# A change to a kernel

A Trainium2 kernel in Tile for eight cores. Each change is traced through the code before it is run; then its result is given, and at the end why.

## The inputs

From the reference program:

~~~python
D_MODEL = 1024
BATCH = 1
SEQ = 512
DEPTH = 1
CONV_WIDTH = D_MODEL // 2
CONV_KERNEL = 31
N_HEADS = 8
HEAD_DIM = 64
ATT_WIDTH = N_HEADS * HEAD_DIM
N_BRANCH = 2
D_FF = -(-8 * D_MODEL // (3 * 256)) * 256
IN_COLS = 2 * CONV_WIDTH + 3 * ATT_WIDTH + N_BRANCH * D_MODEL
Q_BLOCK = 128
EPS = 1e-6
FOX_HEADS = 8
FOX_WIDTH = FOX_HEADS * HEAD_DIM
DIFF_HEADS = 4
DIFF_QK_DIM = 64
DIFF_V_DIM = 2 * DIFF_QK_DIM
DIFF_WIDTH = DIFF_HEADS * DIFF_V_DIM
MIX_WIDTH = FOX_WIDTH + DIFF_WIDTH
D_FF_2 = ((8 * D_MODEL + 767) // 768) * 256
BLOCK_Q = 128
NEG_INF = -1e30
SPLIT_SIZES = (
    FOX_WIDTH,
    FOX_WIDTH,
    FOX_WIDTH,
    FOX_HEADS,
    2 * DIFF_HEADS * DIFF_QK_DIM,
    2 * DIFF_HEADS * DIFF_QK_DIM,
    DIFF_WIDTH,
)
IN_WIDTH = sum(SPLIT_SIZES)
_drawn_inputs = setup_float32
def setup_float32(seed=0):
    out = dict(first_inputs(seed))
    for name, value in second_inputs(seed + 1).items():
        if name != "x":
            out[name + "_2"] = value
    return out
def setup_float32(seed=0):
    import zlib
    import numpy as np
    out = dict(_drawn_inputs(seed))
    spreads = {}
    factors = {'pre_mix_g': 4.247,
     'post_mix_g': 4.002,
     'pre_ffn_g': 4.256,
     'post_ffn_g': 5.415,
     'conv_b': 4.513,
     'conv_ln_g': 7.31,
     'conv_ln_b': 7.859,
     'mix_norm_g_2': 4.346,
     'lambda_q1_2': 200.0,
     'lambda_k1_2': 4.554,
     'lambda_q2_2': 84.72,
     'lambda_k2_2': 23.272,
     'diff_norm_g_2': 24.225,
     'ffn_norm_g_2': 5.349,
     'final_norm_g_2': 23.182}
    for name, (base, spread) in spreads.items():
        noise = np.random.default_rng([zlib.crc32(name.encode()), seed]).standard_normal(out[name].shape)
        drawn = base * np.exp(spread * noise) if base else spread * noise
        out[name] = __import__('jax').numpy.asarray(drawn.astype(out[name].dtype))
    for name, factor in factors.items():
        out[name] = (out[name] * factor).astype(out[name].dtype)
    return out
def setup_inputs():
    return {k: jnp.asarray(v).astype(jnp.bfloat16) for k, v in setup_float32(0).items()}
~~~

## The kernel

This version passes the check below.

~~~python
import contextlib
import ml_dtypes
import numpy as np
from concourse import bass, mybir
from concourse.libnrt import PhysicalAddress, get_dma_mask_from_physical, logical_to_physical_core_id
BF = mybir.dt.bfloat16
H = mybir.dt.float16
F32 = mybir.dt.float32
A = mybir.ActivationFunctionType
OP = mybir.AluOpType
AX = mybir.AxisListType
G = [list(range(8))]
ALL = ("core_a", "core_b", "hbm")
EPS = 1e-6
NEG = -1e30
def input_shard_spec():
    return {
        "ada_w": (None, ALL, None),
        "c": (None, ALL),
        "conv_w": (None, None, ALL),
        "conv_b": (None, ALL),
        "w_ffn_out": (None, ALL, None),
        "b_forget_2": (None, ALL),
        "w_gate_2": (None, None, ALL),
        "w_up_2": (None, None, ALL),
        "w_down_2": (None, ALL, None),
    }
I32 = mybir.dt.int32
ET = mybir.EngineType
def _consts():
    b = ml_dtypes.bfloat16
    i = np.arange(128)
    up = lambda m: m.astype(np.float32)
    ident = np.eye(128, dtype=np.float32)
    ones = np.ones((128, 128), np.float32)
    negtri = -up(i[:, None] >= i[None, :])
    mask_s = np.where(i[:, None] >= i[None, :], NEG, 0.0)
    mask_q = np.where(i[None, :] > i[:, None], NEG, 0.0)
    id2 = 0.5 * up((i[:, None] % 64) == np.arange(64)[None, :])
    tri = up(i[:, None] <= i[None, :])
    cb = np.concatenate([negtri, -ones, mask_s, mask_q, tri, id2], 1).astype(b)
    t = np.arange(512, dtype=np.float64)
    kd = np.zeros((8, 2, 512), np.float16)
    for r in range(8):
        v = t * 2.0 ** (-2.0 * (r // 2 + 1))
        hi = v.astype(np.float16)
        kd[r, 0] = hi
        kd[r, 1] = v - hi.astype(np.float64)
    return ident.astype(b), cb, kd
def kernel(tc, ins, outs):
    nc = tc.nc
    out = outs[0]
    pid = nc.partition_id()
    id_np, cb_np, kd_np = _consts()
    id_d = nc.inline_tensor(id_np, name="c_id")
    cb_d = nc.inline_tensor(cb_np, name="c_cb")
    kd_d = nc.inline_tensor(kd_np, name="c_kd")
    order = {ET.PE, ET.Activation, ET.DVE, ET.Pool, ET.SP}
    with (
        tc.sbuf_pool(name="sb", bufs=1) as sb,
        tc.psum_pool(name="ps", bufs=8) as pp,
        contextlib.ExitStack() as region,
    ):
        region.enter_context(tc.manual_schedule(engines=order))
        V_, S_, P_, T_ = nc.vector, nc.scalar, nc.gpsimd, nc.tensor
        def T(name, shape, dt=BF, tag=None, bufs=1):
            return sb.tile(shape, dt, name=name, tag=tag or name, bufs=bufs)
        def bank(dt=F32):
            return pp.tile([128, 512 if dt == F32 else 1024], dt, tag="b", name="bank")
        def exch(pairs, **kw):
            with tc.collective(replica_groups=G, shared_outs=[o for o, _ in pairs], sems=len(pairs)) as cc:
                inc = [
                    cc.remote_dma_broadcast_einops(o, i, remote_sem=q, **kw) for q, (o, i) in zip(cc.sems, pairs)
                ]
                last = cc.last_trigger
                for q, n, (o, _) in zip(cc.sems, inc, pairs):
                    cc.wait_inc(q, n, acquire=[o])
            return last
        def held(dma, trigger):
            tc.add_manual_dep(
                dma.ins, trigger.ins.name,
                mybir.DependencyInfo(mybir.DependencyClass.Sync, mybir.DependencyReason.DATA), reason="send first",
            )
        def lnexp():
            S_.preload_act_table_set("natural_log_exp_and_others")
        crow = T("crow", [1, 128])
        nc.sync.dma_start(out=crow[:], in_=ins["c"][0:1, :])
        ada = T("ada", [128, 6144], tag="ada")
        S_.dma_start(out=ada[:, 0:2048], in_=ins["ada_w"][0, :, 0:2048])
        vecA = T("vecA", [64, 128])
        vecB = T("vecB", [64, 128])
        vo = {}
        def load_vecs(eng, tile, col, items):
            r0 = 0
            for name, rows in items:
                src = ins[name]
                d = tile[r0:r0 + rows, :]
                if name == "final_norm_g_2":
                    v = src[:].rearrange("(r c) -> r c", c=128)
                elif name in ("conv_ln_g", "conv_ln_b"):
                    v = src[0, :].rearrange("(r a p) -> a r p", r=8, a=4)
                    d = d.rearrange("a (r p) -> a r p", r=8)
                else:
                    v = src[0, :].rearrange("(r c) -> r c", c=128)
                eng.dma_start(out=d, in_=v)
                vo[name] = col + r0
                r0 += rows
        V_.memset(vecA[:], 0.0)
        load_vecs(nc.sync, vecA, 0, [("ada_b", 48), ("pre_mix_g", 8)])
        ident = T("ident", [128, 128])
        nc.sync.dma_start(out=ident[:], in_=id_d[:, :])
        xt = T("xt", [128, 4, 1024], tag="wo")
        xsrc = ins["x"][0].rearrange("(i p) d -> p i d", p=128)
        for i in range(4):
            (nc.sync if i % 2 else S_).dma_start(out=xt[:, i, :], in_=xsrc[:, i, :])
        w1 = T("w1", [128, 8, 320], tag="w1")
        w_in = ins["w_in"][0]
        src = w_in[:, 0:2560].rearrange("(k p) (j c) -> p k j c", p=128, j=5)
        for k in range(8):
            nc.sync.dma_start(
                out=w1[:, k, :].rearrange("p (j c) -> p j c", j=5), in_=src[:, k, :, bass.ds(pid * 64, 64)]
            )
        cwr = T("cwr", [33, 2, 64])
        P_.memset(cwr[:], 0.0)
        P_.memset(vecB[:], 0.0)
        for n, lo, hi in (("conv_w", 0, 31), ("conv_b", 32, 33)):
            src = ins[n][0] if n == "conv_w" else ins[n][0:1, :]
            P_.dma_start(out=cwr[lo:hi, :, :], in_=src.unsqueeze(1).to_broadcast([hi - lo, 2, 64]))
        load_vecs(P_, vecB, 64, [
            ("post_mix_g", 8), ("pre_ffn_g", 8), ("post_ffn_g", 8), ("mix_norm_g_2", 8), ("ffn_norm_g_2", 8),
            ("conv_ln_g", 4), ("conv_ln_b", 4), ("diff_norm_g_2", 1), ("final_norm_g_2", 8),
        ])
        wg1 = T("wg1", [128, 8, 256])
        cb = T("cb", [128, 704])
        nc.sync.dma_start(out=cb[:], in_=cb_d[:, :])
        for k in range(2):
            nc.sync.dma_start(
                out=wg1[:, 4 * k:4 * k + 4, :],
                in_=w_in[512 * k:512 * k + 512, 2560:4608].rearrange("(k p) c -> p k c", p=128)[
                    :, :, bass.ds(pid * 256, 256)
                ],
            )
        negtri, negones, mask_s, mask_q, tri = [cb[:, 128 * j:128 * j + 128] for j in range(5)]
        id2 = cb[:, 640:704]
        xs_tok = T("xs_tok", [64, 1024])
        nc.sync.dma_start(out=xs_tok[:], in_=ins["x"][0, bass.ds(pid * 64, 64), :])
        def rows(dst, src):
            for h in range(2):
                nc.sync.dma_start(out=dst[:, 512 * h:512 * h + 512], in_=src[:, 512 * h:512 * h + 512])
        wco = T("wco", [128, 4, 1024])
        wao = T("wao", [128, 4, 1024])
        for t, n in ((wco, "w_conv_out"), (wao, "w_att_out")):
            for a in range(4):
                nc.sync.dma_start(
                    out=t[:, a, :], in_=ins[n][0].rearrange("(r a p) c -> a r p c", r=8, a=4)[a]
                )
        for j in range(4):
            lo = 2048 + 1024 * j
            nc.sync.dma_start(out=ada[:, lo:lo + 1024], in_=ins["ada_w"][0, :, lo:lo + 1024])
        wo = T("wo", [128, 8, 1024], tag="wo")
        def load_wo(ks):
            return [nc.sync.dma_start(out=wo[:, k, :], in_=ins["w_o"][0, 128 * k:128 * k + 128, :]) for k in ks]
        load_wo(range(4))
        o1024 = T("o1024", [128, 128])
        o512 = T("o512", [128, 128])
        o128 = T("o128", [128, 128])
        ones = T("ones", [128, 128])
        zer = T("zer", [128, 512])
        V_.memset(zer[:], 0.0)
        V_.memset(ones[:], 1.0)
        epst = T("epst", [128, 1], F32)
        def warm(n, p=None):
            p = bank() if p is None else p
            for _ in range(n):
                T_.matmul(p[:], lhsT=zer[:, 0:128], rhs=zer[:], start=True, stop=True)
        warm(5)
        V_.memset(epst[:], EPS)
        V_.memset(o1024[:], 1.0 / 1024)
        V_.memset(o512[:], 1.0 / 512)
        V_.memset(o128[:], 1.0 / 128)
        lnexp()
        def rsqrt(dst, src, scale=1.0, bias=None):
            p = dst.shape[0]
            tmp = T("lnt", [128, 256], F32)
            t = tmp[0:p, 0:dst.shape[1]]
            S_.activation(out=t, in_=src, func=A.Ln, scale=scale, bias=epst[0:p, :] if bias is None else bias)
            S_.activation(out=dst, in_=t, func=A.Exp, scale=-0.5)
        U = T("U", [128, 560], H)
        P_.memset(U[:], 0.0)
        idh = T("idh", [128, 128], H)
        vT = T("vT", [128, 128], F32)
        pc_ = bank()
        T_.matmul(pc_[:, 0:1], lhsT=crow[:], rhs=ones[0:1, 0:1], start=True, stop=True)
        warm(4)
        def V(name, n):
            return vT[:, vo[name]:vo[name] + n]
        ce = T("ce", [128, 2], F32)
        cact = T("cact", [128, 2])
        V_.tensor_scalar(out=ce[:, 0:1], in0=pc_[:, 0:1], scalar1=-1.0, scalar2=80.0, op0=OP.mult, op1=OP.min)
        S_.activation(out=ce[:, 0:1], in_=ce[:, 0:1], func=A.Exp)
        V_.tensor_scalar(out=ce[:, 0:1], in0=ce[:, 0:1], scalar1=1.0, scalar2=None, op0=OP.add)
        V_.reciprocal(ce[:, 0:1], ce[:, 0:1])
        V_.tensor_tensor(out=ce[:, 1:2], in0=ce[:, 0:1], in1=pc_[:, 0:1], op=OP.mult)
        V_.tensor_copy(cact[:, 0:1], ce[:, 1:2])
        V_.tensor_tensor(out=cact[:, 1:2], in0=ce[:, 1:2], in1=cact[:, 0:1], op=OP.subtract)
        modp = T("modp", [128, 48], F32)
        modr = [T("modr0", [128, 8, 16], F32), T("modr1", [128, 8, 32], F32)]
        mod = T("mod", [128, 48], F32)
        def ada_mm(n, lo, hi):
            p = bank()
            for m in range(lo, hi):
                T_.matmul(p[:, 2 * m:2 * m + 2], lhsT=ada[:, m * 128:(m + 1) * 128], rhs=cact[:], start=True, stop=True)
            return p
        def ada_send(n, lo, hi, p):
            V_.tensor_reduce(
                out=modp[:, lo:hi], in_=p[:, 2 * lo:2 * hi].rearrange("p (f t) -> p f t", t=2), axis=AX.X, op=OP.add
            )
            exch([(modr[n][:], modp[:, lo:hi])], repeat="R p f -> S p R f")
        def ada_fin(n, lo, hi):
            V_.tensor_reduce(
                out=mod[:, lo:hi], in_=modr[n][:].rearrange("p r f -> p f r"), axis=AX.X, op=OP.add
            )
            V_.tensor_tensor(out=mod[:, lo:hi], in0=mod[:, lo:hi], in1=V("ada_b", 48)[:, lo:hi], op=OP.add)
        sh1, sc1, ga1, sh2, sc2, ga2 = [mod[:, 8 * j:8 * j + 8] for j in range(6)]
        ss = T("ss", [128, 4, 2], F32)
        st = T("st", [128, 4], F32)
        rs = T("rs", [128, 4], F32)
        junk = T("junk", [128, 1024], tag="snd", bufs=4)
        dg = [T("dg%d" % i, [128, 128], H) for i in range(4)]
        def x_stat(i):
            S_.activation(out=junk[:, 0:512], in_=xt[:, i, 0:512], func=A.Square, accum_out=ss[:, i, 0:1])
            V_.tensor_tensor_reduce(
                out=junk[:, 512:1024], in0=xt[:, i, 512:1024], in1=xt[:, i, 512:1024], scale=1.0, scalar=0.0,
                op0=OP.mult, op1=OP.add, accum_out=ss[:, i, 1:2],
            )
            V_.tensor_tensor(out=st[:, i:i + 1], in0=ss[:, i, 0:1], in1=ss[:, i, 1:2], op=OP.add)
        def x_fin(i):
            rsqrt(rs[:, i:i + 1], st[:, i:i + 1], scale=1.0 / 1024)
            V_.tensor_scalar(out=dg[i][:], in0=idh[:], scalar1=rs[:, i:i + 1], scalar2=None, op0=OP.mult)
            for ft in range(8):
                T_.matmul(
                    px[ft][:, i * 128:(i + 1) * 128], lhsT=xt[:, i, ft * 128:(ft + 1) * 128], rhs=dg[i][:],
                    start=True, stop=True,
                )
        x_stat(0)
        ada_send(0, 0, 16, ada_mm(0, 0, 16))
        warm(4)
        pva = bank(BF)
        T_.transpose(pva[:, 64:128], vecA[:], ident[0:64, 0:64])
        V_.tensor_copy(vT[:, 0:64], pva[:, 64:128])
        px = [bank() for _ in range(8)]
        x_stat(1)
        V_.tensor_copy(idh[:], ident[:])
        warm(5, px[7])
        x_fin(0)
        x_stat(2)
        x_fin(1)
        x_stat(3)
        ada_fin(0, 0, 16)
        x_fin(2)
        x_fin(3)
        g1 = T("g1", [128, 8], F32)
        V_.scalar_tensor_tensor(out=g1[:], in0=sc1, scalar=1.0, in1=V("pre_mix_g", 8), op0=OP.add, op1=OP.mult)
        hT = T("hT", [128, 8, 512], H, tag="h8", bufs=3)
        for ft in range(8):
            if ft % 2:
                S_.activation(
                    out=hT[:, ft, :], in_=px[ft][:], func=A.Identity, scale=g1[:, ft:ft + 1], bias=sh1[:, ft:ft + 1]
                )
            else:
                V_.tensor_scalar(
                    out=hT[:, ft, :], in0=px[ft][:], scalar1=g1[:, ft:ft + 1], scalar2=sh1[:, ft:ft + 1],
                    op0=OP.mult, op1=OP.add,
                )
        S_.preload_act_table_set("exp_and_others")
        pu, pqk = bank(), bank()
        cwT = T("cwT", [128, 34], F32)
        pcw = bank(BF)
        T_.transpose(pcw[:, 0:33], cwr[:].rearrange("p a b -> p (a b)"), ident[0:33, 0:33])
        V_.tensor_copy(cwT[:, 0:33], pcw[:, 0:33])
        wdg = T("wdg", [128, 8, 2, 64])
        P_.memset(wdg[64:128, 7, 1, :], 0.0)
        for h in range(2):
            for g in range(2):
                n = 8 - (h and g)
                P_.tensor_tensor(
                    out=wdg[64 * h:64 * h + 64, 0:n, g, :],
                    in0=id2[64 * h:64 * h + 64, :].unsqueeze(1).to_broadcast([64, n, 64]),
                    in1=cwT[64 * h:64 * h + 64, 16 * g + h:16 * g + h + 2 * n - 1:2].unsqueeze(2).to_broadcast(
                        [64, n, 64]
                    ),
                    op=OP.mult,
                )
        for k in range(8):
            for p, lo in ((pu, 0), (pqk, 128)):
                T_.matmul(p[:], lhsT=w1[:, k, lo:lo + 128], rhs=hT[:, k, :], start=(k == 0), stop=(k == 7))
        qT = T("qT", [64, 512], H)
        kT = T("kT", [64, 512], H)
        sg = T("sg", [64, 512], H)
        V_.tensor_copy(kT[:], pqk[64:128, :])
        S_.activation(out=sg[:], in_=pu[64:128, :], func=A.Tanh, scale=0.5)
        S_.activation(out=qT[:], in_=pqk[0:64, :], func=A.Copy, scale=0.125)
        S_.preload_act_table(A.Softplus)
        V_.scalar_tensor_tensor(out=U[0:64, 30:542], in0=sg[:], scalar=1.0, in1=pu[0:64, :], op0=OP.add, op1=OP.mult)
        V_.tensor_copy(U[64:128, 29:541], U[0:64, 30:542])
        pvv = bank()
        for j in range(4):
            for k in range(8):
                T_.matmul(
                    pvv[:, j * 64:(j + 1) * 64], lhsT=hT[:, k, j * 128:(j + 1) * 128], rhs=w1[:, k, 256:320],
                    start=(k == 0), stop=(k == 7),
                )
        zb = [None] * 4
        sp = [T("sp%d" % j, [128, 512], tag="sp", bufs=8) for j in range(4)]
        at = [T("at%d" % j, [128, 512], H, tag="sp", bufs=8) for j in range(4)]
        spl = [T("spl%d" % j, [128, 512], tag="rc", bufs=4) for j in range(4)]
        for j in (3, 2, 1, 0):
            zb[j] = bank()
            c0 = 128 * j
            T_.matmul(zb[j][:, c0:512], lhsT=kT[:, c0:c0 + 128], rhs=qT[:, c0:512], start=True, stop=False)
            T_.matmul(zb[j][:, c0:c0 + 128], lhsT=ident[:], rhs=mask_s, start=False, stop=True)
            sf32 = T("sf%d" % j, [128, 512], F32, tag="snd", bufs=4)
            S_.activation(out=sf32[:, c0:512], in_=zb[j][:, c0:512], func=A.Softplus)
            V_.tensor_copy(sp[j][:, c0:512], sf32[:, c0:512])
            V_.tensor_tensor(out=spl[j][:, c0:512], in0=sf32[:, c0:512], in1=sp[j][:, c0:512], op=OP.subtract)
        S_.preload_act_table_set("exp_and_others")
        pc, pc2 = bank(), pvv
        for m in range(8):
            lw = wdg[:, m, :, :].rearrange("p a b -> p (a b)")
            T_.matmul(pc[:], lhsT=lw, rhs=U[:, 2 * m:2 * m + 512], start=(m == 0), stop=(m == 7))
            T_.matmul(pc2[:, 256:272], lhsT=lw, rhs=U[:, 2 * m + 512:2 * m + 528], start=(m == 0), stop=(m == 7))
        vv = T("vv", [128, 4, 64], H)
        V_.tensor_copy(vv[:].rearrange("p a b -> p (a b)"), pvv[:, 0:256])
        su_ = T("su_", [64, 8, 64], H)
        cvb = T("cvb", [64, 512], F32, tag="snd", bufs=4)
        S_.activation(out=cvb[:, 0:496], in_=pc[64:128, 16:512], func=A.Identity, bias=cwT[64:128, 32:33])
        S_.activation(out=cvb[:, 496:512], in_=pc2[64:128, 256:272], func=A.Identity, bias=cwT[64:128, 32:33])
        V_.tensor_tensor(
            out=su_[:].rearrange("p s t -> p (s t)"), in0=pc[0:64, :], in1=cvb[:], op=OP.add
        )
        ru = T("ru", [128, 4, 64], H)
        tr = exch([(ru[:], su_[:])], rearrange="R (a p) S f -> S (R p) a f", sizes={"a": 4})
        held(load_wo(range(4, 8))[0], tr)
        pxs = bank(BF)
        T_.transpose(pxs[:, 512:576], vecB[:], ident[0:64, 0:64])
        for ft in range(8):
            T_.transpose(pxs[:, ft * 64:ft * 64 + 64], xs_tok[:, ft * 128:(ft + 1) * 128], ident[0:64, 0:64])
        V_.tensor_copy(vT[:, 64:128], pxs[:, 512:576])
        hl = T("hl", [128, 8], F32)
        V_.tensor_scalar(out=hl[:, 0:8], in0=vT[:, vo["conv_ln_g"]:vo["conv_ln_g"] + 8], scalar1=0.5, scalar2=None, op0=OP.mult)
        def mean_of(p, src, w, nk):
            for k in range(nk):
                T_.matmul(p, lhsT=w[:], rhs=src[:, k, :], start=(k == 0), stop=(k == nk - 1))
        for j in (3, 2, 1, 0):
            for i in range(3, j - 1, -1):
                for l, h in enumerate((spl, sp)):
                    T_.matmul(
                        zb[j][:, 128 * i:512], lhsT=negtri if i == j else negones, rhs=h[i][:, 128 * i:512],
                        start=False, stop=(i == j and l == 1), skip_group_check=True,
                    )
            S_.activation(out=at[j][:, 128 * j:512], in_=zb[j][:, 128 * j:512], func=A.Exp)
        sgate = [T("sgate%d" % j, [128, 8, 64], H) for j in range(2)]
        rgate = [T("rgate%d" % j, [128, 8, 64], H) for j in range(2)]
        def gate_mm(p, j, ks):
            for k in ks:
                T_.matmul(
                    p[:], lhsT=wg1[:, k, j * 128:(j + 1) * 128], rhs=hT[:, k, :], start=(k == 0), stop=(k == 7)
                )
        def gate_out(p, j):
            S_.activation(out=sgate[j][:], in_=p[:].rearrange("p (s t) -> p s t", s=8), func=A.Tanh, scale=0.5)
        pg0, pg1 = bank(), bank()
        pm = bank()
        mean_of(pm[:, 0:64], ru, o512, 4)
        uc = T("uc", [128, 4, 64], F32)
        V_.tensor_tensor(
            out=uc[:], in0=ru[:], in1=pm[:, 0:64].unsqueeze(1).to_broadcast([128, 4, 64]), op=OP.subtract
        )
        usq = T("usq", [128, 4, 64])
        S_.activation(out=usq[:], in_=uc[:], func=A.Square)
        gate_mm(pg0, 0, range(4))
        pm2 = pm
        mean_of(pm2[:, 64:128], usq, o512, 4)
        nx = T("nx", [128, 64], F32)
        ny = T("ny", [128, 64], I32)
        nt = T("nt", [128, 64], F32)
        nyf = ny[:].bitcast(F32)
        V_.tensor_scalar(out=nx[:], in0=pm2[:, 64:128], scalar1=EPS, scalar2=None, op0=OP.add)
        V_.tensor_scalar(
            out=ny[:], in0=nx[:].bitcast(I32), scalar1=-0.5, scalar2=1597463007.0, op0=OP.mult, op1=OP.add
        )
        for _ in range(2):
            V_.tensor_tensor(out=nt[:], in0=nyf, in1=nyf, op=OP.mult)
            V_.scalar_tensor_tensor(out=nt[:], in0=nt[:], scalar=-0.5, in1=nx[:], op0=OP.mult, op1=OP.mult)
            V_.scalar_tensor_tensor(out=nyf, in0=nt[:], scalar=1.5, in1=nyf, op0=OP.add, op1=OP.mult)
        V_.tensor_tensor(out=uc[:], in0=uc[:], in1=nyf.unsqueeze(1).to_broadcast([128, 4, 64]), op=OP.mult)
        po = bank()
        for j in range(4):
            T_.matmul(
                po[0:64, 128 * j:512], lhsT=vv[:, j, :], rhs=at[j][:, 128 * j:512], start=(j == 0), stop=(j == 3)
            )
        so = T("so", [64, 8, 64], H)
        S_.activation(out=so[:].rearrange("p s t -> p (s t)"), in_=po[0:64, :], func=A.Copy)
        ro = T("ro", [128, 4, 64], H)
        exch([(ro[:], so[:])], rearrange="R (a p) S f -> S (R p) a f", sizes={"a": 4})
        xs = T("xs", [128, 8, 64], F32)
        S_.activation(out=xs[:].rearrange("p a b -> p (a b)"), in_=pxs[:, 0:512], func=A.Copy)
        gate_mm(pg0, 0, range(4, 8))
        gate_out(pg0, 0)
        wh = T("wh", [128, 4, 64], F32)
        th = T("th", [128, 4, 64], F32)
        us = T("us", [128, 4, 64], H)
        for a in range(4):
            V_.tensor_scalar(
                out=wh[:, a, :], in0=uc[:, a, :], scalar1=hl[:, a:a + 1], scalar2=hl[:, 4 + a:5 + a],
                op0=OP.mult, op1=OP.add,
            )
            S_.activation(
                out=th[:, a, :], in_=uc[:, a, :], func=A.Tanh, scale=hl[:, a:a + 1], bias=hl[:, 4 + a:5 + a]
            )
        gate_mm(pg1, 1, range(8))
        gate_out(pg1, 1)
        tr = exch(
            [(rgate[j][:], sgate[j][:]) for j in range(2)],
            rearrange="R P S F -> S P R F",
        )
        wf = T("wf", [128, 8, 2, 352])
        fsrc = ins["w_ffn_in"][0].rearrange("(k p) (j c) -> p k j c", p=128, j=2)
        for k in range(8):
            d = nc.sync.dma_start(out=wf[:, k, :, :], in_=fsrc[:, k, :, bass.ds(pid * 352, 352)])
            if k == 0:
                held(d, tr)
        wd = T("wd", [128, 3, 1024], tag="wd")
        for m, q in enumerate((128, 128, 96)):
            rows(wd[0:q, m, :], ins["w_ffn_out"][0, 128 * m:128 * m + q, :])
        lnexp()
        V_.scalar_tensor_tensor(out=us[:], in0=th[:], scalar=1.0, in1=wh[:], op0=OP.add, op1=OP.mult)
        def shard_mm(ps, w, src, nk):
            for m in range(8):
                w0 = 64 * (m % (8 // len(ps)))
                for k in range(nk):
                    T_.matmul(
                        ps[m * len(ps) // 8][:, w0:w0 + 64], lhsT=w[:, k, m * 128:(m + 1) * 128], rhs=src(k),
                        start=(k == 0), stop=(k == nk - 1),
                    )
        pcv, pa = bank(), bank()
        shard_mm([pa], wao, lambda k: ro[:, k, :], 4)
        shard_mm([pcv], wco, lambda k: us[:, k, :], 4)
        pad = ada_mm(1, 16, 48)
        m1 = T("m1", [128, 8, 64], H, tag="snd", bufs=4)
        m2 = T("m2", [128, 8, 64], H, tag="snd", bufs=4)
        mg = T("mg", [128, 8, 64], H)
        v3 = lambda p: p[:].rearrange("p (m t) -> p m t", m=8)
        pj = lambda p, j: p[:].rearrange("p (r j t) -> p r j t", r=4, j=2)[:, :, j, :]
        for m, r0, p in ((m1, 4, pa), (m2, 0, pcv)):
            for j in range(2):
                g = rgate[j][:, r0:r0 + 4]
                V_.scalar_tensor_tensor(
                    out=m[:, j:8:2, :], in0=g, scalar=1.0, in1=pj(p, j), op0=OP.add, op1=OP.mult
                )
        V_.tensor_tensor(out=mg[:], in0=m1[:], in1=m2[:], op=OP.add)
        ada_send(1, 16, 48, pad)
        py = [bank(), bank()]
        shard_mm(py, wo, lambda k: mg[:, k, :], 8)
        ada_fin(1, 16, 48)
        gg1 = T("gg1", [128, 8], F32)
        V_.scalar_tensor_tensor(out=gg1[:], in0=ga1, scalar=0.5, in1=V("post_mix_g", 8), op0=OP.mult, op1=OP.mult)
        gg2 = T("gg2", [128, 8], F32)
        V_.tensor_tensor(out=gg2[:], in0=ga2, in1=V("post_ffn_g", 8), op=OP.mult)
        g2 = T("g2", [128, 8], F32)
        V_.scalar_tensor_tensor(out=g2[:], in0=sc2, scalar=1.0, in1=V("pre_ffn_g", 8), op0=OP.add, op1=OP.mult)
        sh2h = T("sh2h", [128, 8], H)
        V_.tensor_copy(sh2h[:], sh2)
        cnt = [0]
        sent = []
        HALF = (slice(0, 4), slice(4, 8))
        def yv(ps, h):
            return ps[h][:, 0:256].rearrange("p (m t) -> p m t", m=4)
        def rstd_of(parts, half=1.0, w0=7):
            cnt[0] += 1
            n = cnt[0]
            sq = T("sq%d" % n, [128, 8, 64], tag="sq", bufs=2)
            for src, z in zip(parts, HALF):
                S_.activation(out=sq[:, z, :], in_=src, func=A.Square, scale=half)
            p = bank()
            warm(1)
            mean_of(p[:, 0:64], sq, o1024, 8)
            warm(w0)
            r = T("rr%d" % n, [128, 64], H, tag="rr", bufs=2)
            rsqrt(r[:], p[:, 0:64])
            return r[:].unsqueeze(1)
        def bc(v):
            return v.unsqueeze(2).to_broadcast([128, v.shape[1], 64])
        def residual(ps, gg, xin, name, half=1.0):
            xo = T(name, [128, 8, 64], F32, tag="xres", bufs=4)
            if gg is None:
                for h, z in enumerate(HALF):
                    V_.tensor_tensor(out=xo[:, z, :], in0=yv(ps, h), in1=xin[:, z, :], op=OP.add)
                return xo
            yg = T(name + "g", [128, 8, 64], H, tag="yg")
            r = rstd_of([yv(ps, 0), yv(ps, 1)], half)
            for h, z in enumerate(HALF):
                V_.tensor_tensor(out=yg[:, z, :], in0=yv(ps, h), in1=bc(gg[:, z]), op=OP.mult)
            for z in HALF:
                V_.tensor_tensor(out=yg[:, z, :], in0=yg[:, z, :], in1=r.to_broadcast([128, 4, 64]), op=OP.mult)
                V_.tensor_tensor(out=xo[:, z, :], in0=yg[:, z, :], in1=xin[:, z, :], op=OP.add)
            return xo
        def norm_gather(xin, g, name, sh=None):
            cuts = ((0, 2), (2, 4), (4, 8))
            hs = [T(name + "h%d" % q, [128, hi - lo, 64], H, tag="hsh%d" % q, bufs=2) for q, (lo, hi) in enumerate(cuts)]
            ha = T(name, [128, 8, 512], H, tag="h8", bufs=3)
            xg = T(name + "x", [128, 8, 64], H, tag="yg")
            r = rstd_of([xin[:, z, :] for z in HALF], 1.0, 9)
            for z in HALF:
                V_.tensor_tensor(out=xg[:, z, :], in0=xin[:, z, :], in1=bc(g[:, z]), op=OP.mult)
            for q, (lo, hi) in enumerate(cuts):
                V_.tensor_tensor(
                    out=hs[q][:], in0=xg[:, lo:hi, :], in1=r.to_broadcast([128, hi - lo, 64]), op=OP.mult
                )
                if sh is not None:
                    V_.tensor_tensor(out=hs[q][:], in0=hs[q][:], in1=bc(sh[:, lo:hi]), op=OP.add)
            sent[:] = [exch([(ha[:, lo:hi, :], hs[q][:]) for q, (lo, hi) in enumerate(cuts)], repeat="R p k t -> S p k (R t)")]
            return ha
        MS = (128, 128, 96)
        def ffn(ha, wi, wdn, name):
            pg = [bank() for _ in range(6)]
            def up(m, j, k):
                T_.matmul(
                    pg[2 * m + j][0:MS[m], :], lhsT=wi[:, k, j, 128 * m:128 * m + MS[m]], rhs=ha[:, k, :],
                    start=(k == 0), stop=(k == 7),
                )
            for k in range(4):
                for m in range(3):
                    for j in range(2):
                        up(m, j, k)
            S_.preload_act_table(A.Silu)
            z = [T(name + "z%d" % m, [128, 512], H, tag="z%d" % m) for m in range(3)]
            for m in range(3):
                q = MS[m]
                for j in range(2):
                    for k in range(4, 8):
                        up(m, j, k)
                zs = T(name + "zs%d" % m, [128, 512], H, tag="zs", bufs=2)
                S_.activation(out=zs[0:q, :], in_=pg[2 * m][0:q, :], func=A.Silu)
                V_.tensor_tensor(out=z[m][0:q, :], in0=pg[2 * m + 1][0:q, :], in1=zs[0:q, :], op=OP.mult)
            lnexp()
            cuts = ((0, 2), (2, 4), (4, 6), (6, 7), (7, 8))
            snd = [
                T(name + "snd%d" % q, [128, 8, hi - lo, 64], H, tag="snd" if q < 4 else "snd4", bufs=4 if q < 4 else 1)
                for q, (lo, hi) in enumerate(cuts)
            ]
            rcv = [
                T(name + "rcv%d" % q, [128, 8, 64 * (hi - lo)], H, tag="rc" if q < 4 else "rc4", bufs=4 if q < 4 else 1)
                for q, (lo, hi) in enumerate(cuts)
            ]
            def down(p, ft, m):
                q = MS[m]
                T_.matmul(
                    p[:], lhsT=wdn[0:q, m, 128 * ft:128 * ft + 128], rhs=z[m][0:q, :], start=(m == 0), stop=(m == 2)
                )
            pd = [bank(), bank()]
            for m in range(3):
                for h in range(2):
                    down(pd[h], h, m)
            for ft in range(2, 8):
                pd.append(bank())
                for m in range(3):
                    down(pd[ft], ft, m)
            for ft in range(8):
                c, (lo, _) = [(c, z_) for c, z_ in enumerate(cuts) if z_[0] <= ft < z_[1]][0]
                if ft % 2 == 0:
                    S_.activation(out=snd[c][:, :, ft - lo, :], in_=v3(pd[ft]), func=A.Copy)
                else:
                    V_.tensor_copy(snd[c][:, :, ft - lo, :], v3(pd[ft]))
            sent[:] = [exch(
                [(rcv[c][:], snd[c][:].rearrange("p s f t -> p s (f t)")) for c in range(5)],
                rearrange="R P S F -> S P R F",
            )]
            ps = [bank(), bank()]
            for c, (lo, hi) in enumerate(cuts):
                w0 = 64 * (lo % 4)
                for r in range(8):
                    T_.matmul(
                        ps[lo // 4][:, w0:w0 + 64 * (hi - lo)], lhsT=ident[:], rhs=rcv[c][:, r, :],
                        start=(r == 0), stop=(r == 7),
                    )
            return ps
        x1 = residual(py, gg1[:], xs, "x1", 0.5)
        h2a = norm_gather(x1, g2[:], "h2a", sh2h[:])
        w2 = T("w2", [128, 8, 449], tag="w1")
        w_in2 = ins["w_in_2"][0].rearrange("(k p) c -> p k c", p=128)
        fj = w_in2[:, :, 0:1536].rearrange("p k (j c) -> p k j c", j=3)
        dj = w_in2[:, :, 1544:2568].rearrange("p k (j c) -> p k j c", j=2)
        for k in range(8):
            d = nc.sync.dma_start(
                out=w2[:, k, 0:192].rearrange("p (j c) -> p j c", j=3), in_=fj[:, k, :, bass.ds(pid * 64, 64)]
            )
            if k == 0:
                held(d, sent[0])
            nc.sync.dma_start(
                out=w2[:, k, 321:449].rearrange("p (j c) -> p j c", j=2), in_=dj[:, k, :, bass.ds(pid * 64, 64)]
            )
        nc.sync.dma_start(out=w2[:, :, 192:193], in_=w_in2[:, :, 1536:1544][:, :, bass.ds(pid, 1)])
        nc.sync.dma_start(
            out=w2[:, :, 193:321], in_=w_in2[:, :, 2568:3080][:, :, bass.ds((pid // 2) * 128, 128)]
        )
        wo2 = T("wo2", [128, 8, 1024])
        def load_wo2(ks):
            fox = ins["w_out_2"][0, 0:512, :].rearrange("(r a p) c -> a r p c", r=8, a=4)
            return [
                nc.sync.dma_start(
                    out=wo2[:, k, :], in_=fox[k] if k < 4 else ins["w_out_2"][0, 128 * k:128 * k + 128, :]
                )
                for k in ks
            ]
        load_wo2(range(4, 7))
        lamv = T("lamv", [1, 4, 64])
        for j, n in enumerate(("lambda_q1_2", "lambda_k1_2", "lambda_q2_2", "lambda_k2_2")):
            P_.dma_start(out=lamv[:, j, :], in_=ins[n][0:1, :])
        bfr = T("bfr", [128, 1])
        P_.dma_start(out=bfr[:], in_=ins["b_forget_2"][0:1, 0:1].to_broadcast([128, 1]))
        kaf = T("kaf", [66, 512], H)
        qaf = T("qaf", [66, 512], H)
        kad = T("kad", [66, 512], H)
        qad = T("qad", [66, 512], H)
        P_.dma_start(out=kad[64:66, :], in_=kd_d[bass.ds(pid, 1), :, :].rearrange("o a b -> (o a) b"))
        P_.memset(qaf[64:66, :], 1.0)
        P_.memset(qad[64:66, :], 1.0)
        cf = T("cf", [1, 128], F32)
        P_.memset(cf[:], 1.0)
        py = ffn(h2a, wf, wd, "f1")
        held(load_wo2((7, 0, 1, 2, 3))[0], sent[0])
        lp = T("lp", [1, 2, 64], F32)
        V_.tensor_tensor(out=lp[:], in0=lamv[:, 0:4:2, :], in1=lamv[:, 1:4:2, :], op=OP.mult)
        le = T("le", [1, 2], F32)
        V_.tensor_reduce(out=le[:], in_=lp[:], axis=AX.X, op=OP.add)
        S_.activation(out=le[:], in_=le[:], func=A.Exp)
        lam = T("lam", [1, 2], F32)
        V_.scalar_tensor_tensor(
            out=lam[:, 0:1], in0=le[:, 0:1], scalar=0.2, in1=le[:, 1:2], op0=OP.add, op1=OP.subtract
        )
        lsc = T("lsc", [1, 4], F32)
        V_.tensor_scalar(out=lam[:, 1:2], in0=lam[:, 0:1], scalar1=-1.0, scalar2=None, op0=OP.mult)
        V_.scalar_tensor_tensor(
            out=lsc[:, 0:1], in0=lam[:, 0:1], scalar=1.0, in1=lam[:, 1:2], op0=OP.max, op1=OP.max
        )
        V_.reciprocal(lsc[:, 0:1], lsc[:, 0:1])
        V_.tensor_tensor(out=lsc[:, 1:2], in0=lsc[:, 0:1], in1=lam[:, 0:1], op=OP.mult)
        V_.scalar_tensor_tensor(
            out=lsc[:, 2:3], in0=lsc[:, 0:1], scalar=EPS, in1=lsc[:, 0:1], op0=OP.mult, op1=OP.mult
        )
        nbf = T("nbf", [128, 1], F32)
        V_.tensor_scalar(out=nbf[:], in0=bfr[:], scalar1=-1.0, scalar2=None, op0=OP.mult)
        x2 = residual(py, gg2[:], x1, "x2")
        h3a = norm_gather(x2, V("mix_norm_g_2", 8), "h3a")
        wf2 = T("wf2", [128, 8, 2, 352], tag="ada")
        for k in range(8):
            for j, n in enumerate(("w_gate_2", "w_up_2")):
                d = nc.sync.dma_start(out=wf2[:, k, j, :], in_=ins[n][0, 128 * k:128 * k + 128, :])
                if k == j == 0:
                    held(d, sent[0])
        wd2 = T("wd2", [128, 3, 1024], tag="wd")
        for m, q in enumerate((128, 128, 96)):
            nc.sync.dma_start(out=wd2[0:q, m, :], in_=ins["w_down_2"][0, 128 * m:128 * m + q, :])
        tokw = lambda k, j: h3a[:, k, 128 * j:128 * j + 128]
        B = [bank() for _ in range(8)]
        pl = B[0]
        T_.matmul(pl[:, 0:3], lhsT=cf[:], rhs=lsc[:, 0:3], start=True, stop=True)
        lsb = T("lsb", [128, 3], F32)
        V_.tensor_copy(lsb[:], pl[:, 0:3])
        dgn = T("dgn", [128, 1], F32)
        V_.tensor_scalar(out=dgn[:], in0=V("diff_norm_g_2", 1), scalar1=0.8, scalar2=None, op0=OP.mult)
        pqd, pqf, pvv = B[1:3], B[3], B[4:6]
        def qk_mm(p, lo, ks, t0=0, t1=512):
            for k in ks:
                T_.matmul(
                    p[:, 0:t1 - t0], lhsT=w2[:, k, lo:lo + 128], rhs=h3a[:, k, t0:t1], start=(k == 0), stop=(k == 7)
                )
        def v_mm(j):
            c = 193 * (j % 2)
            for k in range(8):
                T_.matmul(
                    pvv[j // 2][:, c:c + 193], lhsT=tokw(k, j), rhs=w2[:, k, 128:321], start=(k == 0), stop=(k == 7)
                )
        qs = 0.125
        qk_mm(pqd[0], 321, range(4), 0, 256)
        qk_mm(pqd[1], 321, range(4), 256, 512)
        qk_mm(pqf, 0, range(4))
        qk_mm(pqd[0], 321, range(4, 8), 0, 256)
        qk_mm(pqd[1], 321, range(4, 8), 256, 512)
        S_.activation(out=qad[0:64, 0:256], in_=pqd[0][0:64, 0:256], func=A.Copy, scale=qs)
        V_.tensor_copy(kad[0:64, 256:512], pqd[1][64:128, 0:256])
        S_.activation(out=qad[0:64, 256:512], in_=pqd[1][0:64, 0:256], func=A.Copy, scale=qs)
        V_.tensor_copy(kad[0:64, 0:256], pqd[0][64:128, 0:256])
        class Head:
            def __init__(self, q, k, name):
                self.q, self.k = q, k
                self.nm = T(name + "nm", [128, 4], F32)
                self.l = T(name + "l", [128, 4], F32)
                self.e = [T(name + "e%d" % i, [128, 512], H, tag="sp", bufs=8) for i in range(4)]
                self.d = T(name + "d", [128, 4, 128], H)
                self.t = [T(name + "t%d" % i, [128, 512], H, tag="rc" if i < 2 else "snd", bufs=4) for i in range(4)]
            def rows(self, i, p):
                n = 128 * (i + 1)
                T_.matmul(p[:, 0:n], lhsT=self.q[:, 128 * i:n], rhs=self.k[:, 0:n], start=True, stop=False)
                T_.matmul(p[:, 128 * i:n], lhsT=ident[:], rhs=mask_q, start=False, stop=True)
                z = slice(i, i + 1)
                V_.tensor_reduce(out=self.nm[:, z], in_=p[:, 0:n], axis=AX.X, op=OP.max, negate=True)
                S_.activation(
                    out=self.e[i][:, 0:n], in_=p[:, 0:n], func=A.Exp, bias=self.nm[:, z], accum_out=self.l[:, z]
                )
            def inv(self, i0, i1):
                z = slice(i0, i1)
                V_.reciprocal(self.l[:, z], self.l[:, z])
                for i in range(i0, i1):
                    V_.tensor_scalar(
                        out=self.d[:, i, :], in0=idh[:], scalar1=self.l[:, i:i + 1], scalar2=None, op0=OP.mult
                    )
            def cols(self, i, p, act):
                n = 128 * (i + 1)
                for j in range(i + 1):
                    z = slice(128 * j, 128 * j + 128)
                    T_.matmul(p[:, z], lhsT=self.e[i][:, z], rhs=self.d[:, i, :], start=True, stop=True)
                if act:
                    S_.activation(out=self.t[i][:, 0:n], in_=p[:, 0:n], func=A.Copy)
                else:
                    V_.tensor_copy(self.t[i][:, 0:n], p[:, 0:n])
            def pv(self, po, w, i, c):
                for j in range(i + 1):
                    T_.matmul(
                        po[:, c:c + 128], lhsT=w(j), rhs=self.t[i][:, 128 * j:128 * j + 128],
                        start=(j == 0), stop=(j == i),
                    )
        hd = Head(qad, kad, "d")
        hf = Head(qaf, kaf, "f")
        pv4 = [p[:, 0:386].rearrange("p (j c) -> p j c", j=2) for p in pvv]
        fy = T("fy", [128, 4], F32)
        fa = T("fa", [128, 4], F32)
        va = T("va", [128, 4, 64], H)
        dv = T("dv", [128, 4, 128], H)
        HB = (slice(0, 2), slice(2, 4))
        def fy_of(h):
            V_.tensor_scalar(
                out=fy[:, HB[h]], in0=pv4[h][:, :, 64], scalar1=-1.0, scalar2=nbf[:, 0:1], op0=OP.mult, op1=OP.add
            )
        v_mm(0)
        v_mm(1)
        fy_of(0)
        S_.activation(out=dv[:, HB[0], :], in_=pv4[0][:, :, 65:193], func=A.Copy)
        hd.rows(0, B[0])
        S_.activation(out=va[:, HB[0], :], in_=pv4[0][:, :, 0:64], func=A.Copy)
        hd.rows(1, B[1])
        v_mm(2)
        hd.rows(2, B[2])
        v_mm(3)
        fy_of(1)
        V_.scalar_tensor_tensor(out=fa[:], in0=fy[:], scalar=-1.0, in1=fy[:], op0=OP.mult, op1=OP.min)
        S_.activation(out=fa[:], in_=fa[:], func=A.Exp)
        S_.activation(out=fa[:], in_=fa[:], func=A.Ln, bias=1.0)
        hd.rows(3, B[6])
        fs = T("fs", [128, 4], F32)
        V_.scalar_tensor_tensor(out=fs[:], in0=fy[:], scalar=0.0, in1=fa[:], op0=OP.max, op1=OP.add)
        fh = T("fh", [128, 2, 4], H)
        V_.tensor_copy(fh[:, 0, :], fs[:])
        V_.tensor_tensor(out=fh[:, 1, :], in0=fs[:], in1=fh[:, 0, :], op=OP.subtract)
        qk_mm(pqf, 0, range(4, 8))
        S_.activation(out=qaf[0:64, :], in_=pqf[0:64, :], func=A.Copy, scale=qs)
        hd.inv(0, 3)
        pcs = B[7]
        for j in range(4):
            for h in range(2):
                T_.matmul(
                    pcs[:, j:4], lhsT=ones[:] if j else tri, rhs=fh[:, h, 0:4 - j],
                    start=(j == h == 0), stop=(j == 3 and h == 1),
                )
        warm(1, B[4])
        hd.cols(0, B[0], True)
        hd.cols(1, B[1], True)
        warm(1, B[4])
        cs2 = T("cs2", [128, 4, 2], H)
        V_.tensor_copy(cs2[:, :, 0], pcs[:, 0:4])
        V_.tensor_tensor(out=cs2[:, :, 1], in0=pcs[:, 0:4], in1=cs2[:, :, 0], op=OP.subtract)
        hd.inv(3, 4)
        for j in range(4):
            T_.matmul(pcs[64:66, 128 * j:128 * j + 128], lhsT=cs2[:, j, :], rhs=idh[:], start=True, stop=True)
        V_.tensor_copy(kaf[0:64, :], pqf[64:128, :])
        S_.activation(out=kaf[64:66, :], in_=pcs[64:66, :], func=A.Copy)
        hd.cols(2, B[2], False)
        hd.cols(3, B[6], True)
        warm(1, B[4])
        S_.activation(out=dv[:, HB[1], :], in_=pv4[1][:, :, 65:193], func=A.Copy)
        S_.activation(out=va[:, HB[1], :], in_=pv4[1][:, :, 0:64], func=A.Copy)
        hf.rows(0, B[0])
        hf.rows(1, B[1])
        hf.rows(2, B[3])
        hf.inv(0, 2)
        dvj = lambda j: dv[:, j, :]
        pod = [B[7], B[2]]
        for i in range(3):
            hd.pv(pod[0], dvj, i, 128 * i)
        sd = T("sd", [128, 8, 64], H)
        sd2 = sd[:].rearrange("p s t -> p (s t)")
        rd = T("rd", [128, 8, 64], H)
        hd.pv(pod[1], dvj, 3, 0)
        S_.activation(out=sd2[:, 0:384], in_=pod[0][:, 0:384], func=A.Copy)
        S_.activation(out=sd2[:, 384:512], in_=pod[1][:, 0:128], func=A.Copy)
        exch([(rd[:], sd[:])], rearrange="R P S F -> S P R F")
        hf.rows(3, B[4])
        hf.inv(2, 3)
        hf.cols(0, B[6], True)
        hf.cols(1, B[5], False)
        warm(1, B[7])
        hf.inv(3, 4)
        hf.cols(2, B[0], True)
        hf.cols(3, B[1], False)
        pof = [B[3], B[4]]
        vaj = lambda j: va[:, j, :]
        sf = T("sf", [64, 8, 64], H)
        sf2 = sf[:].rearrange("p s t -> p (s t)")
        for i in range(3):
            hf.pv(pof[0][0:64], vaj, i, 128 * i)
        hf.pv(pof[1][0:64], vaj, 3, 0)
        dt_ = T("dt_", [128, 4, 64], F32, tag="th")
        do_ = T("do_", [128, 4, 64], F32, tag="wh")
        V_.tensor_scalar(out=dt_[:], in0=rd[:, 1:8:2, :], scalar1=lsb[:, 1:2], scalar2=None, op0=OP.mult)
        V_.scalar_tensor_tensor(
            out=do_[:], in0=rd[:, 0:8:2, :], scalar=lsb[:, 0:1], in1=dt_[:], op0=OP.mult, op1=OP.subtract
        )
        S_.activation(out=sf2[:, 0:384], in_=pof[0][0:64, 0:384], func=A.Copy)
        V_.tensor_copy(sf2[:, 384:512], pof[1][0:64, 0:128])
        dsq = T("dsq", [128, 256])
        S_.activation(out=dsq[:], in_=do_[:].rearrange("p a b -> p (a b)"), func=A.Square)
        rf = T("rf", [128, 4, 64], H)
        exch([(rf[:], sf[:])], rearrange="R (a p) S f -> S (R p) a f", sizes={"a": 4})
        pds = bank()
        T_.matmul(pds[:, 0:256], lhsT=o128[:], rhs=dsq[:], start=True, stop=True)
        warm(3)
        dr = T("dr", [128, 256], F32)
        rsqrt(dr[:], pds[:, 0:256], bias=lsb[:, 2:3])
        dn = T("dn", [128, 4, 64], H)
        V_.scalar_tensor_tensor(
            out=dn[:].rearrange("p a b -> p (a b)"), in0=do_[:].rearrange("p a b -> p (a b)"), scalar=dgn[:, 0:1],
            in1=dr[:], op0=OP.mult, op1=OP.mult,
        )
        py = [bank(), bank()]
        shard_mm(py, wo2, lambda k: rf[:, k, :] if k < 4 else dn[:, k - 4, :], 8)
        x3 = residual(py, None, x2, "x3")
        h4a = norm_gather(x3, V("ffn_norm_g_2", 8), "h4a")
        py = ffn(h4a, wf2, wd2, "f2")
        x4 = residual(py, None, x3, "x4")
        sq = T("sq9", [128, 8, 64], tag="sq", bufs=2)
        for z in HALF:
            S_.activation(out=sq[:, z, :], in_=x4[:, z, :], func=A.Square)
        xg = T("x5g", [128, 8, 64], H, tag="yg")
        for z in HALF:
            V_.tensor_tensor(out=xg[:, z, :], in0=x4[:, z, :], in1=bc(V("final_norm_g_2", 8)[:, z]), op=OP.mult)
        prc = bank()
        for h in range(2):
            for k in range(8):
                T_.matmul(
                    prc[64 * h:64 * h + 64, 0:1], lhsT=sq[:, k, :], rhs=o1024[:, 0:1], start=(k == 0), stop=(k == 7)
                )
        rc = T("rc_", [128, 1], F32)
        rsqrt(rc[:], prc[:, 0:1])
        ot = T("ot", [128, 512])
        oa = T("oa", [128, 4, 1024], tag="ada")
        pts = [bank(H) for q in range(2)]
        for q in range(2):
            for h in range(2):
                for k in range(2):
                    T_.transpose(pts[q][64 * h:64 * h + 64, 128 * k:128 * k + 128], xg[:, 4 * h + 2 * q + k, :], idh[:])
        V_.tensor_scalar(out=ot[:, 0:256], in0=pts[0][:, 0:256], scalar1=rc[:, 0:1], scalar2=None, op0=OP.mult)
        S_.activation(out=ot[:, 256:512], in_=pts[1][:, 0:256], func=A.Copy, scale=rc[:, 0:1])
        with tc.collective(replica_groups=G, shared_outs=[oa[:]], sems=4) as cc:
            for arm in tc.SwitchCoreId([ET.Pool], n=256):
                phys = [logical_to_physical_core_id(lg, arm.node_id_4 & 1) for lg in range(128)]
                me = phys.index(arm.pa.phys)
                chip = phys[me - me % 8:me - me % 8 + 8]
                masks = [get_dma_mask_from_physical(c, chip[0]) for c in chip]
                to = PhysicalAddress.from_phys(chip[0])
                r = me % 8
                row = 64 * (r % 2)
                for c in range(4):
                    h, q = c // 2, c % 2
                    cc.remote_dma(
                        oa[row:row + 64, r // 2, 256 * c:256 * c + 256], ot[64 * h:64 * h + 64, 256 * q:256 * q + 256],
                        remote_sem=cc.sems[c], pid=to.pnc, routing_id=to.rid, dma_engine_mask=masks[r],
                    )
                if r == 0:
                    for c in range(4):
                        cc.wait_inc(
                            cc.sems[c], sum(m.bit_count() for m in masks), acquire=[oa[:, :, 256 * c:256 * c + 256]]
                        )
        with tc.If(pid == 0):
            od = out[0].rearrange("(s p) c -> p s c", p=128)
            for c in range(4):
                z = slice(256 * c, 256 * c + 256)
                (S_ if c % 2 else nc.sync).dma_start(out=od[:, :, z], in_=oa[:, :, z])
~~~

## The check

Each version is built for the chip and then run in the instruction-level simulator with its race detector on. The run must end, and the outputs must be finite and agree with the reference within bounds. A version can fail by a data race, a semaphore race, a deadlock, NaN or inf, wrong values, a read of memory that it has not written, or a refusal by the build. The simulator fills memory that was never written with NaN and refuses most reads of bytes that still belong to an earlier tile. Tile gives a tile its slot at its first write; tiles of one tag take their slots in the order in which the code first writes them, while other ready work may be reordered; a deadlock over slots is found when the kernel is built. The race detector takes semaphore waits and drains, with what follows from them, as order. Queue order serves between TensorE's matmuls and transposes, except in the row-tile case below; on another engine it does not order a compute instruction's write after an earlier compute instruction's read, whatever the distance. It also counts as data races, when nothing orders them, two engines on one PSUM bank and 32-partition quadrant, reads included; two matmuls from different row tiles of one tiling mode into one bank and quadrant; and two Pool instructions in which different Q7 cores both read or both write the same 16 partitions, the cores being counted from each operand's start partition. A wait on an engine's compute instruction covers its earlier compute instructions. Most reads of SBUF or PSUM bytes last written under another tensor's name are refused, padding included.

## Change 1, to the kernel above

~~~diff
--- before.py
+++ after.py
@@ -699,12 +699,14 @@
                 self.e = [T(name + "e%d" % i, [128, 512], H, tag="sp", bufs=8) for i in range(4)]
                 self.d = T(name + "d", [128, 4, 128], H)
                 self.t = [T(name + "t%d" % i, [128, 512], H, tag="rc" if i < 2 else "snd", bufs=4) for i in range(4)]
-            def rows(self, i, p):
+            def rows(self, i, p, first=()):
                 n = 128 * (i + 1)
                 T_.matmul(p[:, 0:n], lhsT=self.q[:, 128 * i:n], rhs=self.k[:, 0:n], start=True, stop=False)
                 T_.matmul(p[:, 128 * i:n], lhsT=ident[:], rhs=mask_q, start=False, stop=True)
                 z = slice(i, i + 1)
                 V_.tensor_reduce(out=self.nm[:, z], in_=p[:, 0:n], axis=AX.X, op=OP.max, negate=True)
+                for o, src in first:
+                    S_.activation(out=o, in_=src, func=A.Copy)
                 S_.activation(
                     out=self.e[i][:, 0:n], in_=p[:, 0:n], func=A.Exp, bias=self.nm[:, z], accum_out=self.l[:, z]
                 )
@@ -715,15 +717,20 @@
                     V_.tensor_scalar(
                         out=self.d[:, i, :], in0=idh[:], scalar1=self.l[:, i:i + 1], scalar2=None, op0=OP.mult
                     )
-            def cols(self, i, p, act):
-                n = 128 * (i + 1)
-                for j in range(i + 1):
-                    z = slice(128 * j, 128 * j + 128)
-                    T_.matmul(p[:, z], lhsT=self.e[i][:, z], rhs=self.d[:, i, :], start=True, stop=True)
-                if act:
-                    S_.activation(out=self.t[i][:, 0:n], in_=p[:, 0:n], func=A.Copy)
-                else:
-                    V_.tensor_copy(self.t[i][:, 0:n], p[:, 0:n])
+            def cols(self, i, ps, act):
+                m = (i + 1) // len(ps)
+                for h, (p, on_act) in enumerate(zip(ps, act)):
+                    z0 = 128 * m * h
+                    for j in range(m):
+                        z = slice(z0 + 128 * j, z0 + 128 * j + 128)
+                        T_.matmul(
+                            p[:, 128 * j:128 * j + 128], lhsT=self.e[i][:, z], rhs=self.d[:, i, :], start=True, stop=True
+                        )
+                    o = self.t[i][:, z0:z0 + 128 * m]
+                    if on_act:
+                        S_.activation(out=o, in_=p[:, 0:128 * m], func=A.Copy)
+                    else:
+                        V_.tensor_copy(o, p[:, 0:128 * m])
             def pv(self, po, w, i, c):
                 for j in range(i + 1):
                     T_.matmul(
@@ -773,8 +780,8 @@
                     start=(j == h == 0), stop=(j == 3 and h == 1),
                 )
         warm(1, B[4])
-        hd.cols(0, B[0], True)
-        hd.cols(1, B[1], True)
+        hd.cols(0, [B[0]], (True,))
+        hd.cols(1, [B[1]], (True,))
         warm(1, B[4])
         cs2 = T("cs2", [128, 4, 2], H)
         V_.tensor_copy(cs2[:, :, 0], pcs[:, 0:4])
@@ -784,34 +791,35 @@
             T_.matmul(pcs[64:66, 128 * j:128 * j + 128], lhsT=cs2[:, j, :], rhs=idh[:], start=True, stop=True)
         V_.tensor_copy(kaf[0:64, :], pqf[64:128, :])
         S_.activation(out=kaf[64:66, :], in_=pcs[64:66, :], func=A.Copy)
-        hd.cols(2, B[2], False)
-        hd.cols(3, B[6], True)
+        hd.cols(2, [B[2]], (False,))
+        hd.cols(3, [B[6]], (True,))
         warm(1, B[4])
         S_.activation(out=dv[:, HB[1], :], in_=pv4[1][:, :, 65:193], func=A.Copy)
         S_.activation(out=va[:, HB[1], :], in_=pv4[1][:, :, 0:64], func=A.Copy)
         hf.rows(0, B[0])
         hf.rows(1, B[1])
         hf.rows(2, B[3])
-        hf.inv(0, 2)
-        dvj = lambda j: dv[:, j, :]
-        pod = [B[7], B[2]]
-        for i in range(3):
-            hd.pv(pod[0], dvj, i, 128 * i)
         sd = T("sd", [128, 8, 64], H)
         sd2 = sd[:].rearrange("p s t -> p (s t)")
         rd = T("rd", [128, 8, 64], H)
+        dvj = lambda j: dv[:, j, :]
+        pod = [B[7], B[2]]
+        hd.pv(pod[0], dvj, 0, 0)
+        hd.pv(pod[0], dvj, 1, 128)
+        hd.pv(pod[0], dvj, 2, 256)
+        hf.rows(3, B[4], [(sd2[:, 0:384], pod[0][:, 0:384])])
         hd.pv(pod[1], dvj, 3, 0)
-        S_.activation(out=sd2[:, 0:384], in_=pod[0][:, 0:384], func=A.Copy)
         S_.activation(out=sd2[:, 384:512], in_=pod[1][:, 0:128], func=A.Copy)
         exch([(rd[:], sd[:])], rearrange="R P S F -> S P R F")
-        hf.rows(3, B[4])
+        warm(1, B[5])
+        hf.inv(0, 2)
         hf.inv(2, 3)
-        hf.cols(0, B[6], True)
-        hf.cols(1, B[5], False)
-        warm(1, B[7])
+        hf.cols(0, [B[6]], (True,))
+        hf.cols(1, [B[5]], (False,))
         hf.inv(3, 4)
-        hf.cols(2, B[0], True)
-        hf.cols(3, B[1], False)
+        hf.cols(2, [B[0]], (True,))
+        hf.cols(3, [B[1], B[7]], (False, True))
+        warm(2, B[2])
         pof = [B[3], B[4]]
         vaj = lambda j: va[:, j, :]
         sf = T("sf", [64, 8, 64], H)
@@ -833,7 +841,7 @@
         exch([(rf[:], sf[:])], rearrange="R (a p) S f -> S (R p) a f", sizes={"a": 4})
         pds = bank()
         T_.matmul(pds[:, 0:256], lhsT=o128[:], rhs=dsq[:], start=True, stop=True)
-        warm(3)
+        warm(2)
         dr = T("dr", [128, 256], F32)
         rsqrt(dr[:], pds[:, 0:256], bias=lsb[:, 2:3])
         dn = T("dn", [128, 4, 64], H)
~~~

### Trace

1. The diff, hunk by hunk.
 - `rows` gains `first`, a list of ScalarE copies placed between the VectorE max and the ScalarE Exp.
 - `cols` takes lists of banks and engine flags, and divides its 128-column blocks among them.
 - `hd.cols(0)` and `hd.cols(1)` get one-element lists with banks B[0] and B[1].
 - `hd.cols(2)` and `hd.cols(3)` likewise, with B[2] and B[6]. `sd`, `sd2` and `rd` are defined earlier. `hf.rows(3, B[4], ...)` moves before `hd.pv(pod[1], ...)` and the `rd` exchange, and carries the copy of `pod[0]` into `sd2[:, 0:384]`.
 - `hf.inv(0, 2)` moves behind that exchange. `warm(1, B[5])` is new, `warm(1, B[7])` goes, `hf.cols(3)` uses B[1] and B[7], and `warm(2, B[2])` is new.
 - The `warm(3)` beside `pds` becomes `warm(2)`.

2. `cols` indices. For i=0 with one bank, m=1 and z0=0: block 0 goes to p[:, 0:128] and t[0][:, 0:128]. For i=2 with one bank, m=3: blocks 0, 1, 2 go to columns 0:384, as before. For i=3 with [B[1], B[7]], m=2. At h=0, e[3] columns 0:128 and 128:256 go to B[1] 0:256, and VectorE copies them to t[3][:, 0:256]. At h=1, z0=256: e[3] columns 256:384 and 384:512 go to B[7] 0:256, and ScalarE copies them to t[3][:, 256:512]. All 512 columns are covered once. `hf.pv(..., 3, 0)` reads j=0..3 as t[3][:, 128j:128j+128], every byte of which was written under that name. The indexing agrees.

3. Do the two evacuating engines collide in PSUM? The pages of the Trainium skill on PSUM call two engines on one bank and quadrant an error, even for reads. Here VectorE reads B[1] and ScalarE reads B[7], two live tiles in different banks. Each read depends on the PE writes to its own tile, which Tile orders with a semaphore. No shared bank remains.

4. Is B[7] free for `hf.cols(3)`? Its history is pcs sums, then pcs[64:66] read by ScalarE into kaf[64:66], then pod[0] matmuls to 0:384, then the ScalarE copy in `first`, then cols(3). Each reuse is an access to the same named tile, so the PE write waits for the copy into sd2. The cs2 reads on VectorE also precede pod[0] as tracked reads. Column 0:256 is then written with `start=True, stop=True` for each block, so no old sum enters. The removed `warm(1, B[7])` only overwrote the bank with zeros, and nothing read them.

5. Does `first` read what it should? At `hf.rows(3, B[4], [(sd2[:, 0:384], pod[0][:, 0:384])])`, `hd.pv` has been traced for i=0,1,2 at c=0,128,256, writing 0:384 in full. Groups: i=0 closes with j=0, i=1 closes with j=1, and i=2 closes with j=2, one after another. The later `start=True` clears bits over the bank, but the earlier groups are complete and the data stays. PE queue order also places rows(3) matmuls in B[4], another bank. The copy is ScalarE from fp32 PSUM to a float16 SBUF tile, a legal operand pair.

6. Could the new engine order lock? PE order is rows 0, 1, 2; pv 0, 1, 2; rows 3; pv 3; warm B[5]; cols. ScalarE order is Exp 0, 1, 2; copy of pod[0]; Exp 3; copy of pod[1]. The pod[0] copy needs pv 0, 1 and 2, which need hd.t[0], hd.t[1] and hd.t[2]; their copies were issued earlier on ScalarE and VectorE. Exp 3 needs the max on VectorE, which needs only rows 3 on PE. pv 3 needs hd.t[3], copied earlier from B[6], and B[2] released by the earlier VectorE copy of cols(2). No later instruction is awaited, so no cycle forms.

7. `hf.inv(0, 2)` moved. It inverts l[:, 0:2] and fills d[:, 0:2]; its first reader is `hf.cols(0, [B[6]], (True,))`, still after it. `hf.inv(2, 3)` precedes cols(2), and `hf.inv(3, 4)` precedes cols(3). Exp 3 writes l[:, 3:4] through `accum_out`, disjoint from l[:, 0:3], and inv(3, 4) waits on it. Each column is inverted once.

8. B[4] earlier in time. Its content was v_mm(0) and v_mm(1); readers were fy_of(0), dv HB[0] and va HB[0], followed by dummy warms. All precede rows(3) in the code. After Exp 3 reads it, pof[1] writes partitions 0:64 as before, with the wait on that read.

9. New dummies. `warm(1, B[5])` overwrites pvv[1], whose last readers are fy_of(1) and the ScalarE copies of dv and va HB[1], all issued earlier and tracked. cols(1) rewrites B[5] 0:256 before its copy. Would `warm(2, B[2])` destroy pod[1]? Its one reader, the copy to sd2[:, 384:512], stands earlier, so the matmul waits; nothing reads B[2] as this tile again. The source `zer` was filled at the start.

10. Exchange of `sd`. Both writes, 0:384 and 384:512, precede `exch([(rd[:], sd[:])], ...)`, and together make 8×64 columns. rd's readers dt_ and do_ still follow. The order of the exchanges on every core is unchanged.

11. Tags. First writes still run d e0..e3 then f e0..e3 on "sp" (8 slots), and t0, t1 on "rc", t2, t3 on "snd", d before f. hf.t[3] is now written by two engines. Its slot's earlier users, the f1 send and receive traffic or d tiles, are recorded accesses released before the slot is given; the ScalarE half is an access of the same tile and needs that release too. Tile tracks tile histories for all engines. `warm(2)` still calls `bank()` once, so the order in which the tiles of tag "b" take their slots is the same; pds and the later banks follow after B's last accessors.

12. The riskiest new access is the ScalarE read of B[7] in cols(3), beside the earlier copy of pod[0] from that bank; the copy inside `first` precedes the new matmuls and Tile orders them. Operands, values and slot order all close, and no wait turns back on a later instruction. The forecast is that the version passes.

Verdict before the run: it passes the check (chance of passing: 90 in 100).

### Result

The version passed the check.

## Why change 1 passed

A near version read memory that it had not written, or went out of bounds:

~~~text
concourse.bass_interp.WorkerFailure: Worker process crashed during simulation: 1 (exit code 1), 2 (exit code 1), 3 (exit code 1), 4 (exit code 1), 5 (exit code 1), 6 (exit code 1), 7 (exit code 1), 8 (exit code 1)
Worker 1 raised RuntimeError: Attempt to read data for psum tensor bank_1233 (id: 69) accessed memory that's potentially conflicting with
- bank_1178 (line 69, id: 61)
(The other workers' errors are in this exception's `raised`, and on stderr.)
~~~

From that version to this one:

~~~diff
--- before.py
+++ after.py
@@ -807,6 +807,6 @@
         hd.pv(pod[0], dvj, 0, 0)
         hd.pv(pod[0], dvj, 1, 128)
+        hd.pv(pod[0], dvj, 2, 256)
         hf.rows(3, B[4], [(sd2[:, 0:384], pod[0][:, 0:384])])
-        hd.pv(pod[0], dvj, 2, 256)
         hd.pv(pod[1], dvj, 3, 0)
         S_.activation(out=sd2[:, 384:512], in_=pod[1][:, 0:128], func=A.Copy)
~~~

The easiest place to break is the ScalarE copy `[(sd2[:, 0:384], pod[0][:, 0:384])]`, which now sits inside `hf.rows(3, ...)`. It reads 384 columns of B[7] on all 128 partitions. Earlier writes under that tile's name are the sums in columns 0:4, two rows at `pcs[64:66, ...]`, and `hd.pv` for i=0 and i=1, which fill 0:256. Only `hd.pv(pod[0], dvj, 2, 256)` fills 256:384, and it now stands above the copy, so every byte read is written.

The near version had that line below `hf.rows(3, ...)`. The copy then read 256:384 with all partitions outside 64:66 unwritten under this tile. The message refuses a PSUM read of `bank_1233` (id 69) because of `bank_1178` (id 61), an earlier bank tile. Counted from one in the order of the code, the 69th tile that `bank()` makes is B[7], and the 61st, eight before it on a tag of eight slots, is the bank of `warm(w0)` in the norm that gives `h3a`. The differing lines fit.

The deciding rule comes from the check's statement and the message: most reads of bytes last written under another tensor's name are refused, the near version's copy among them. Tile orders a read behind the writes traced before it, and does not wait for one traced later.

The split `hf.cols(3, [B[1], B[7]], ...)` writes 0:256 of each bank before reading it, one engine per bank.

On a chip. No chip run of this version is shown, and a pass in the simulator leaves that open.

The trace in hindsight. Step 5 decided it: it checked that pv for i=0, 1 and 2 precedes the copy and fills 0:384, which is exactly what the near version lacked.

Step 11 is false in "the f1 send and receive traffic": `hf.t[3]` has tag "snd", while the receive tiles of f1 use "rc" and "rc4". The step's conclusion on slot order does not depend on it.

Step 12 ranks the read of B[7] in `cols(3)` as riskiest; the run of the near version shows that the copy of `pod[0]` was the more fragile read.

The pass settles the doubts on deadlock and slots in steps 6 and 11 for the simulator.

To carry over. When a PSUM copy is moved into a helper called earlier, check that every matmul filling its column range is traced above that call, under that tile's name.
